# A change to a kernel

A Trainium2 kernel in raw Bass. Each change is traced through the code before it is run; then its result is given, and at the end why.

## The inputs

From the reference program:

~~~python
D_MODEL = 1024
BATCH = 1
SEQ = 256
DEPTH = 2
HEAD_DIM = 64
N_SB_HEADS = 8
N_MOBA_HEADS = 8
N_ATT_HEADS = N_SB_HEADS + N_MOBA_HEADS
ATT_W = N_ATT_HEADS * HEAD_DIM
SB_QBLOCK = 128
MOBA_BLOCK = 256
MOBA_TOPK = 3
MOBA_QBLOCK = 32
N_RET_HEADS = 4
RET_DK = D_MODEL // N_RET_HEADS
RET_DV = 2 * RET_DK
RET_QK_W = N_RET_HEADS * RET_DK
RET_V_W = N_RET_HEADS * RET_DV
RET_CHUNK = 128
D_FF = -(-8 * D_MODEL // 768) * 256
ROPE_THETA = 10000.0
NORM_EPS = 1e-6
GN_EPS = 1e-5
NEG = -1e30
N_EVEN = (DEPTH + 1) // 2
N_ODD = DEPTH // 2
CONV_WIDTH = 512
CONV_GROUPS = 8
CONV_K = 3
MLA_HEADS = 8
MLA_Q_LORA = 256
MLA_KV_LORA = 128
MLA_NOPE = 64
MLA_ROPE = 32
MLA_V = 64
MLA_QK = MLA_NOPE + MLA_ROPE
DIL_PATTERNS = ((128, 1), (512, 4), (2048, 16))
DIL_GROUPS = len(DIL_PATTERNS)
DIL_HEADS = 8
DIL_HEAD_DIM = 64
DIL_WIDTH = DIL_HEADS * DIL_HEAD_DIM
N_BRANCH = 3
Q_BLOCK = 128
EPS = 1e-6
SPLIT_POINTS = tuple(int(v) for v in np.cumsum(SPLIT_SIZES)[:-1])
def setup_inputs(seed=0):
    out = dict(first_inputs(seed))
    for name, value in second_inputs(seed + 1).items():
        if name != "x":
            out[name + "_2"] = value
    return out
def setup_inputs(seed=0):
    import zlib
    import numpy as np
    out = dict(_drawn_inputs(seed))
    spreads = {}
    factors = {'norm_g_2': 2.719,
     'b_gate_2': 2.784,
     'conv_b_2': 6.39,
     'q_a_norm_g_2': 8.0,
     'kv_a_norm_g_2': 8.0,
     'mla_q_norm_g_2': 8.0,
     'mla_k_norm_g_2': 8.0,
     'dil_q_norm_g_2': 8.0,
     'dil_k_norm_g_2': 8.0}
    for name, (base, spread) in spreads.items():
        noise = np.random.default_rng([zlib.crc32(name.encode()), seed]).standard_normal(out[name].shape)
        drawn = base * np.exp(spread * noise) if base else spread * noise
        out[name] = jnp.asarray(drawn.astype(out[name].dtype))
    for name, factor in factors.items():
        out[name] = (out[name] * factor).astype(out[name].dtype)
    return out
~~~

## The kernel

This version passes the check below. Parts that the changes do not touch are left out, as marked.

~~~python
from contextlib import ExitStack
import numpy as np
import concourse.bass as bass
from concourse import mybir
D = 1024
T = 256
P = 128
KT = D // P
HD = 64
D_FF = 2816
FT = D_FF // P
EPS = 1e-6
# ... lines 13 to 34 left out
G_DOWN1 = G_FFN1 + 2 * FT
G_HYB = G_DOWN1 + 8
HYB_TILES = 88 + 24 + 8
G_END = G_HYB + LAYERS2 * HYB_TILES
assert B_HYB % 4 == 0 and HYB_BLOCKS % 4 == 0 and G_HYB % 4 == 0 and HYB_TILES % 4 == 0
C_G0 = 0
C_FINAL = C_G0 + 32
C_RETGN = C_FINAL + 8
C_ADAB = C_RETGN + 16
C_HYB = C_ADAB + 96
L_NORM = 0
L_BGATE = 8
L_CONVW = L_BGATE + 24
L_CONVB = L_CONVW + 12
L_QA = L_CONVB + 4
L_KVA = L_QA + 2
L_DQ = L_KVA + 1
L_DK = L_DQ + 3
LC = L_DK + 3
N_COLS = C_HYB + LAYERS2 * LC
H_BZ, H_DQ, H_DV, H_CZ, H_A = 4, 8, 32, 44, 48
H_MERGE = 64
H_WO = 100
# ... lines 58 to 64 stand in the diff
         "c0", "c1", "c2", "c3", "c4", "c5", "c6", "c7"]
L1_S = len(ATT_S)
L1_T = 8 + 4
L1_O = 8
BESIDE = [[] for _ in range(18)]
for _n in range(H_MERGE - H_CZ):
    BESIDE[0 if _n < 3 else _n - 2 if _n < 12 else _n - 3].append(H_CZ + _n)
TAKEN = [BESIDE[0][:1], BESIDE[0][1:]] + BESIDE[1:17]
TAKEN[9:11] = [TAKEN[9] + TAKEN[10][:1], TAKEN[10][1:]]
ADA_SLOTS = 5
ADA_LATER = 80
RET_PARTS = {}
for _n in range(4):
    for _part, _b in enumerate((31, 32, 33, 35)):
        RET_PARTS.setdefault(_b + 4 * _n, []).insert(0 if _part == 0 else 1, (_n, _part))
ATT_DOTS = sorted([b for b in range(1, 25) if b not in (5, 8, 9, 10, 11, 23)] + [22])
FFN0_DOTS = {}
for _f in range(FT):
    FFN0_DOTS[_f] = [24 + _f + _f // 2] + ([25 + _f + _f // 2] if _f % 2 else [])
DOWN0_DOTS = {b: [57 + n] for n, b in enumerate((0, 1, 2, 4, 6, 8, 10, 12, 14, 16, 18))}
RET_DOTS = [17, 21, 25, 29]
FFN1_DOTS = {_f: [68 + _f] for _f in range(4, 12)}
U_LOW = 320
U_WIDE = T + 2
WEIGHT_TILES = ((256, 640), (0, 384, 128, 512))
PLACES = [((slice(0, T), slice(0, T)), (slice(T, 2 * T), slice(384, 640))),
          ((slice(0, P), slice(T, 384)), (slice(P, T), slice(640, 768)))]
def spans(i):
    return (slice(0, 384), slice(384, 768)) if i >= 8 else (slice(0, P), slice(P, 384))
def by_four(ap):
    return ap.rearrange("p (i r) -> p r i", r=4)
# ... lines 96 to 102 stand in the diff
    def next(self):
        n = self.n
        self.n += 1
        freed = self.base + (n - self.slots + 1 if n >= self.slots else 0)
        return n % self.slots, freed, self.base + n + 1
class Chain:
    def __init__(self, eng, sem):
        self.eng, self.sem, self.n = eng, sem, 0
    def add(self, ins):
        ins.then_inc(self.sem, 1)
        self.n += 1
        return self.n
    def wait(self, n=None):
        self.eng.wait_ge(self.sem, self.n if n is None else n)
    def link(self, ins):
        self.add(ins)
        self.wait()
    def restart(self):
        self.eng.sem_clear(self.sem)
        self.n = 0
def build(nc, a, out):
    fp32 = mybir.dt.float32
    f32r = mybir.dt.float32r
# ... lines 126 to 130 left out
    with ctx:
        def sb(name, shape, dt=fp32, stack=ctx):
            return stack.enter_context(nc.sbuf_tensor(name, shape, dt))
        def sem(name):
            return ctx.enter_context(nc.semaphore(name))
# ... lines 136 to 153 left out
        mark = sb("mark", [P, 40])
        cmask = sb("cmask", [P, 384])
        G = ctx.enter_context(nc.psum_tensor("G", [P, 2, 512], fp32))
        S = ctx.enter_context(nc.psum_tensor("S", [P, 3, 512], fp32))
        Tp = ctx.enter_context(nc.psum_tensor("Tp", [P, 2, 512], fp32))
        O = ctx.enter_context(nc.psum_tensor("O", [P, 512], fp32))
# ... lines 160 to 209 left out
        dist = sb("dist", [P, 768], stack=second)
# ... lines 211 to 213 left out
        dqk = sb("dqk", [P, 24, T], stack=second)
# ... lines 215 to 219 left out
        sn = sb("sn", [P, 2, 1024], stack=second)
        bias = sb("bias", [P, 768], stack=second)
# ... lines 222 to 246 left out
        wuq = sn[:, :, :].rearrange("p a c -> p (a c)")[:, 0:1536].rearrange("p (k n) -> p k n", k=2)
# ... lines 248 to 252 left out
        sqf = sn[:, :, :].rearrange("p a c -> p (a c)")[:, 0:KT * T].rearrange("p (k n) -> p k n", k=KT)
# ... lines 254 to 283 left out
        s_done, s_free = sem("s_done"), sem("s_free")
        t_done, t_free = sem("t_done"), sem("t_free")
        o_done, o_free = sem("o_done"), sem("o_free")
        o_hi = sem("o_hi")
        in_c, in_ones = sem("in_c"), sem("in_ones")
        in_x, in_cols, in_const, in_att = sem("in_x"), sem("in_cols"), sem("in_const"), sem("in_att")
        in_ret, in_hyb, in_small = sem("in_ret"), sem("in_hyb"), sem("in_small")
        ada_first = [sem(f"ada_first{i}") for i in range(8)]
        ada_raw = [sem(f"ada_raw{i}") for i in range(ADA_SLOTS)]
        ada_done = sem("ada_done")
        rows_done, rows_copied = sem("rows_done"), sem("rows_copied")
        cols_done, vec_ready, gain_done = sem("cols_done"), sem("vec_ready"), sem("gain_done")
        silu_col = sem("silu_col")
        silu_c = sem("silu_c")
        cs_wide, cs_copied = sem("cs_wide"), sem("cs_copied")
        rope_ready = sem("rope_ready")
        sb_ln, sb_sp, sb_a = sem("sb_ln"), sem("sb_sp"), sem("sb_a")
        p_ready, pn_ready = sem("p_ready"), sem("pn_ready")
        ah_hi, ah_ready = sem("ah_hi"), sem("ah_ready")
        r_sc, r_pt, r_o, r_of = sem("r_sc"), sem("r_pt"), sem("r_o"), sem("r_of")
        r_sq, r_added, r_norm, r_y, r_hi, r_lo = (sem(n) for n in ("r_sq", "r_added", "r_norm", "r_y", "r_hi", "r_lo"))
        rv_mean, rv_ready = sem("rv_mean"), sem("rv_ready")
        c_ready, cn_ready = sem("c_ready"), sem("cn_ready")
        qk_in, qk_sq, qk_ss, qk_rs, qk_ready = (sem(n) for n in ("qk_in", "qk_sq", "qk_ss", "qk_rs", "qk_ready"))
        d_sq, d_rs, d_norm = sem("d_sq"), sem("d_rs"), sem("d_norm")
# ... lines 309 to 314 stand in the diff
        y_hi, y_lo = sem("y_hi"), sem("y_lo")
        half_done = sem("half_done")
        m_ready, m_hi, m_lo = sem("m_ready"), sem("m_hi"), sem("m_lo")
        lcol_ready = sem("lcol_ready")
        gain0_ready = sem("gain0_ready")
        u_hi, u_lo = sem("u_hi"), sem("u_lo")
        gain_ready = sem("gain_ready")
        shift_hi, shift_lo = sem("shift_hi"), sem("shift_lo")
        un_hi, un_lo = sem("un_hi"), sem("un_lo")
        q_scaled, q_shifted = sem("q_scaled"), sem("q_shifted")
        gate_scaled, gate_silu, up_done = sem("gate_scaled"), sem("gate_silu"), sem("up_done")
        sqf_ready, sqf_summed = sem("sqf_ready"), sem("sqf_summed")
        ra_ready, mf_ready, mf_root = sem("ra_ready"), sem("mf_ready"), sem("mf_root")
        cs_scaled, csq_ready, z_ready = sem("cs_scaled"), sem("csq_ready"), sem("z_ready")
        dve_own, act_own, pool_own = sem("dve_own"), sem("act_own"), sem("pool_own")
        stored = sem("stored")
        def gslot(g):
            return G[:, g % 2, 0:T]
        def entry_gain(l, k):
            c = C_HYB + LC + L_NORM + k
            return cols[:, c:c + 1] if l else gain0[:, k:k + 1]
        def thin(ap):
            return ap.rearrange("p (k c) -> p k c", c=32)
# ... lines 338 to 349 left out
        def _(sp_):
# ... lines 351 to 371 left out
                    sp_.wait_ge(slot_free[g % 4], taken(g))
                sp_.dma_start(out[:, m - 1:m + 1, :], x[:, m - 1:m + 1, :]).then_inc(stored, 16)
            sp_.wait_ge(stored, 16 * KT // 2)
        @block.gpsimd
        def _(pool):
            pool.wait_ge(ada_first[7], 16)
            for r in range(ADA_LATER):
                if r >= ADA_SLOTS:
                    pool.wait_ge(ada_done, r - ADA_SLOTS + 1)
                pool.dma_start(aw[:, r % ADA_SLOTS, :], a["ada"][16 + r]).then_inc(ada_raw[r % ADA_SLOTS], 16)
            pool.wait_ge(t_ready, 33)
            pool.dma_start(bones[:, :], a["bones"]).then_inc(in_hyb, 16)
            pool.dma_start(dist[:, :], a["dist"]).then_inc(in_hyb, 16)
            pool.dma_start(lcs[:, :, :, :], a["lcs"]).then_inc(in_hyb, 16)
            pool.dma_start(rows[:, :, :, :], a["rows"]).then_inc(in_hyb, 16)
            pool.wait_ge(in_hyb, 64)
            for l in range(LAYERS2):
                pool.wait_ge(ss_done, 5 + l)
                pool.dma_start(wuq, a["uq"][l]).then_inc(in_small, 16)
                pool.dma_start(wkv, a["ukv"][l]).then_inc(in_small, 16)
                pool.wait_ge(blk_done, B_HYB + H_DQ + 7 + l * HYB_BLOCKS)
                pool.wait_ge(h_ready, 40 + l * 8)
                for c, o in ((0, 192), (64, 0), (128, T + 192), (192, T)):
# ... lines 395 to 407 stand in the diff
                                           slopes[:, n:n + 1].unsqueeze(2).broadcast_to([P, 2, 64]),
                                           ALU.mult).then_inc(bias_ready, 1)
        @block.tensor
        def _(pe):
            def run(b, g, n_out, k_of, moving, b4=0, g4=0, each_k=None, half=None):
                t = 0
                for m in range(n_out):
                    if g + m >= 2:
                        pe.wait_ge(slot_free[(g + m - 2) % 4], taken(g + m - 2) + g4)
                    o = gslot(g + m)
                    for k in range(k_of):
                        c = t % 8
                        slot = (b + t // 8) % 4
                        if c == 0:
                            pe.wait_ge(w_lo, b + t // 8 + 1 + 4 * b4)
                        if each_k is not None and m == 0:
                            each_k(k)
                        mv = moving(m, k)
                        wh, wl = whi[:, slot, c * P:(c + 1) * P], wlo[:, slot, c * P:(c + 1) * P]
                        pe.matmul(o, wh, mv[:, 0:T], start=(k == 0), stop=False)
                        pe.matmul(o, wh, mv[:, T:2 * T], start=False, stop=False)
                        ins = pe.matmul(o, wl, mv[:, 0:T], start=False, stop=(k == k_of - 1))
                        t += 1
                        if t % 8 == 0:
                            ins.then_inc(blk_done, 1)
                        elif half is not None and k == k_of - 1:
# ... lines 434 to 462 left out
            def run_tokens(b, g, j, b4=0, g4=0, crossed=False):
                for jj, tt in {0: ((0, 0), (0, 1)), 1: ((1, 0), (1, 1)), 2: ((2, 0),), 3: ((3, 0), (2, 1), (3, 1))}[j]:
# ... lines 465 to 483 left out
                    elif jj == 3:
                        ins.then_inc(tok_done, 1)
            def run_two(b, g, base, b4=0, g4=0, src=None, ready=None, second=None):
                src = h if src is None else src
# ... lines 488 to 492 left out
                for k in range(KT):
                    pe.wait_ge(hi_, base + k + 1)
                    for n in range(2):
                        slot = (b + n) % 4
                        for w in (whi, wlo):
                            pe.matmul(o[n], w[:, slot, k * P:(k + 1) * P], src[:, k, 0:T], start=(k == 0 and w is whi),
                                      stop=False)
                for n in range(2):
                    for k in range(KT):
                        if n == 0:
                            pe.wait_ge(lo_, base + k + 1)
                        ins = pe.matmul(o[n], whi[:, (b + n) % 4, k * P:(k + 1) * P], src[:, k, T:2 * T], start=False,
                                        stop=(k == KT - 1))
                    ins.then_inc(blk_done, 1)
            def run_unnormed(b, g, n, src):
# ... lines 508 to 511 left out
                for k in range(KT):
# ... lines 513 to 518 left out
                    for e in range(2):
                        for w in (whi, wlo):
                            pe.matmul(o[e], w[:, (b + e) % 4, k * P:(k + 1) * P], src[:, k, 0:U_WIDE],
                                      start=(k == 0 and w is whi), stop=False)
                for e in range(2):
                    for k in range(KT):
                        if e == 0:
                            pe.wait_ge(un_lo, 8 * n + k + 1)
                        ins = pe.matmul(o[e], whi[:, (b + e) % 4, k * P:(k + 1) * P], src[:, k, U_LOW:U_LOW + U_WIDE],
                                        start=False, stop=(k == KT - 1))
                    ins.then_inc(blk_done, 1)
                for e in (2, 3):
                    to = G[:, (g + e) % 2, 0:U_WIDE]
                    pe.wait_ge(slot_free[(g + e - 2) % 4], taken(g + e - 2))
                    pe.wait_ge(w_lo, b + e + 1)
                    for k in range(KT):
                        wh, wl = (w[:, (b + e) % 4, k * P:(k + 1) * P] for w in (whi, wlo))
                        pe.matmul(to, wh, src[:, k, 0:U_WIDE], start=(k == 0), stop=False)
                        pe.matmul(to, wh, src[:, k, U_LOW:U_LOW + U_WIDE], start=False, stop=False)
                        ins = pe.matmul(to, wl, src[:, k, 0:U_WIDE], start=False, stop=(k == KT - 1))
# ... lines 539 to 553 left out
            def keep_busy(n, bank):
                for _ in range(n):
# ... lines 556 to 583 left out
            def ada_cols(half, vec):
# ... lines 585 to 587 left out
                elif vec:
                    pe.wait_ge(ln_done, 1)
                to = S[:, 2, :] if vec else O
                for m in range(4):
                    ins = pe.matmul(to[:, m:m + 1], adrow[:, vec, m * P:(m + 1) * P], ones[:, 0:1], start=True, stop=True)
# ... lines 593 to 595 left out
            s_ring, t_ring, o_ring = Ring(3), Ring(2), Ring(1)
            def use_s():
                slot, freed, _ = s_ring.next()
                if not (isinstance(freed, int) and freed == 0):
                    pe.wait_ge(s_free, freed)
                return slot
            def use_t():
                slot, freed, _ = t_ring.next()
# ... lines 604 to 606 left out
            def pv_head(odd, parts, ready, bank=None):
                to = O if bank is None else bank
                if not odd and bank is None:
                    _, freed, _ = o_ring.next()
# ... lines 611 to 614 left out
                for n, (v0, v1, p_) in enumerate(parts):
                    pe.matmul(to[o:o + 64, 0:T], v0, p_[:, 0:T], start=(n == 0), stop=False)
                    ins = pe.matmul(to[o:o + 64, P:T], v1, p_[:, T:384], start=False,
# ... lines 618 to 620 left out
            def transposes_p(src):
                slot = use_t()
                for j in range(3):
                    ins = pe.transpose(Tp[:, slot, j * P:(j + 1) * P], src[:, j * P:(j + 1) * P], ident[:, :])
                ins.then_inc(t_done, 1)
# ... lines 626 to 655 left out
            def sb_scores(hh):
                g = 13 + 2 * (hh // 2)
                pe.wait_ge(slot_free[g % 4], taken(g))
                slot = use_s()
# ... lines 660 to 662 left out
                pe.matmul(S[:, slot, T:384], kk[:, P:T], qq[:, P:T], start=True, stop=True).then_inc(s_done, 1)
            def sb_sums(hh):
                slot = use_s()
# ... lines 666 to 668 left out
                pe.matmul(S[:, slot, P:T], ones[:, :], sp[:, hh, T:384], start=False, stop=True).then_inc(s_done, 1)
            def sb_pair(p):
# ... lines 671 to 673 left out
                else:
                    pe.wait_ge(s_free, L1_S)
# ... lines 676 to 679 left out
            def moba_scores(i0):
                slots = [use_s(), use_s()]
                for c0, c1, q0, k1 in ((0, P, 0, P), (P, 384, P, T)):
                    for half in range(2):
                        for e in range(2):
                            g, o = (i0 + e) // 4, 32 * ((i0 + e) % 4)
                            q, kk = mro[o:o + 32, 2 * half + g, q0:q0 + P], mro[o:o + 32, 4 + 2 * half + g, 0:k1]
                            ins = pe.matmul(S[:, slots[e], c0:c1], q, kk, start=(half == 0), stop=(half == 1))
                            if c0 and half:
                                ins.then_inc(s_done, 1)
            for b in range(24):
# ... lines 691 to 703 left out
                elif b >= 4:
# ... lines 705 to 732 left out
            def ret_scores(hh):
# ... lines 734 to 737 left out
                for o, r in ((0, slice(0, T)), (T, slice(P, T))):
# ... lines 739 to 757 left out
            def in_halves(to, w, moving, start):
                for o in (0, P):
                    ins = pe.matmul(to[:, o:o + P], w, moving[:, o:o + P], start=start, stop=True)
                return ins
            def ret_sum(hh):
                slot = use_t()
                pe.wait_ge(r_added, hh + 1)
                if hh == 3:
                    in_halves(Tp[:, slot, 0:T], ones[:, :], sq[:, 4, :], True).then_inc(t_done, 1)
                else:
                    pe.matmul(Tp[:, slot, 0:T], ones[:, :], sq[:, 4, :], start=True, stop=True).then_inc(t_done, 1)
            for b in range(48):
                if b == 0:
                    run_unnormed(B_RET, G_RET, 0, u_ret)
                elif b // 16 == 1:
                    run_tokens(B_RET + b // 4 * 4, G_RET + b // 4 * 4, b % 4)
                elif b == 4:
                    run(B_RET + b, G_RET + b, 1, 8, of_h, each_k=lambda k: pe.wait_ge(h_ready, 16 + k + 1))
                elif b > 4:
                    run(B_RET + b, G_RET + b, 1, 8, of_h)
                if b in RET_PARTS:
                    for hh, part in RET_PARTS[b]:
                        if part == 0:
                            ret_scores(hh)
                        elif part == 1:
                            ret_out(hh)
                        elif part == 3:
# ... lines 785 to 792 left out
            for l in range(LAYERS2):
                b4, g4 = l * (HYB_BLOCKS // 4), l * (HYB_TILES // 4)
                s_ring = Ring(3, L1_S + l * HYB_S)
                t_ring = Ring(2, L1_T + l * HYB_T)
                o_ring = Ring(1, L1_O + l * HYB_O)
                t_base = L1_T + l * HYB_T
                def use_s():
                    slot, freed, _ = s_ring.next()
                    pe.wait_ge(s_free, freed)
                    return slot
                def use_t():
                    slot, freed, _ = t_ring.next()
                    pe.wait_ge(t_free, freed)
                    return slot
                def to_keys(src, at_cols):
                    slot = use_t()
                    for j, c in enumerate(at_cols):
                        ins = pe.transpose(Tp[:, slot, j * P:(j + 1) * P], src[:, c:c + P], ident[:, :])
                    ins.then_inc(t_done, 1)
# ... lines 812 to 843 left out
                def lora_sums(tiles):
# ... lines 845 to 849 left out
                    ins.then_inc(t_done, 1)
                def rotary_key():
# ... lines 852 to 855 left out
                    ins.then_inc(t_done, 1)
                def mla_projections():
                    pe.wait_ge(cn_ready, l + 1)
                    pe.wait_ge(in_small, l * 32 + 32)
                    for tt in range(2):
                        for half in range(2):
                            slot = use_s()
# ... lines 863 to 865 left out
                            ins.then_inc(s_done, 1)
                    for half in range(2):
                        for tt in range(2):
                            slot = use_s()
                            pe.matmul(S[:, slot, :], cF[:, 2, tt * P:(tt + 1) * P], wkv[:, 512 * half:512 * half + 512],
                                      start=True, stop=True).then_inc(s_done, 1)
                def mla_transposes(hh):
# ... lines 873 to 878 left out
                    ins.then_inc(t_done, 1)
                def d_sums(j):
                    slot = use_t()
                    pe.wait_ge(d_sq, l * 24 + j + 2)
                    for n in range(2):
                        for r in (0, 64):
                            c = 64 - r if n else r
                            to = crossed(j) if n else Tp[:, slot, 0:T]
                            ins = pe.matmul(to[c:c + 64, :], bones[r:r + 64, r:r + 64], sq[r:r + 64, (j + n) % 8, :],
                                            start=True, stop=True)
                    ins.then_inc(t_done, 1)
# ... lines 890 to 896 left out
                    if j >= 2 and j % 2 == 0:
                        d_sums(j - 2)
                    if j == 1:
                        lora_sums((0, 1))
                    if j == 2:
                        lora_sums((2,))
                    if j == 3:
                        rotary_key()
                    if j == 5:
                        mla_projections()
                    if j >= 19:
                        mla_transposes(j - 19)
                for j in range(12):
                    if j == 8:
                        pe.wait_ge(hy_ready, l + 1)
                    run_tokens(B_HYB + H_DV + j // 4 * 4, G_HYB + H_DV + j // 4 * 4, j % 4, b4, g4,
                               crossed=j >= 8)
                    if j == 0:
                        d_sums(22)
                    if j < 3:
                        mla_transposes(5 + j)
                def mla_scores(i):
                    slot = use_s()
# ... lines 920 to 944 stand in the diff
                def pair_outs(p):
                    _, freed, _ = o_ring.next()
                    pe.wait_ge(o_free, freed)
                    last = 2 * p + 1
                    n = last + 1 if last < 8 else 8 + 2 * (last - 7)
                    pe.wait_ge(t_free, t_base + (HYB_T - 24 + n))
                    for kt in range(2):
                        for e in range(2):
                            i = 2 * p + e
                            to = O[64 * e:64 * e + 64, 0:T]
                            if i < 8:
                                to, v = to[:, P * kt:T], vm[:, kt, 64 * i:64 * i + 64]
                                w = pt2[:, e, T * kt:T + P * kt]
                            else:
                                v, w = dv[:, kt, 64 * (i - 8):64 * (i - 7)], pt2[:, e, T + T * kt:T + T * (kt + 1)]
                            ins = pe.matmul(to, v, w, start=(kt == 0), stop=(last < 8 and kt == 1))
                    for n in range(4 if last >= 8 else 0):
                        for e in range(2):
                            i = 2 * p + e - 8
                            c = 512 + 512 * (n % 2) + 64 * i
                            ins = pe.matmul(O[64 * e:64 * e + 64, 64 * n:64 * n + 64], dv[:, n // 2, c:c + 64],
                                            pt2[:, e, 64 * n:64 * n + 64], start=False, stop=(n == 3))
                    ins.then_inc(o_done, 1)
                for i in range(17):
                    if i == 0:
                        block1(BESIDE[0][0])
                        for g in range(G_HYB + H_CZ - 4, G_HYB + H_CZ):
                            pe.wait_ge(slot_free[g % 4], taken(g) + g4)
                        pe.wait_ge(t_free, t_base + (HYB_T - 24))
                        pe.wait_ge(d_norm, l * 24 + 24)
                    if i < 8:
# ... lines 976 to 983 stand in the diff
                        block1(j)
                    if i > 8 and i % 2:
                        pair_outs((i - 3) // 2)
                    if i >= 1:
                        pe.wait_ge(weights_ready, l * 16 + i)
                        for tiles in ((0, P, 2 * P),) if i <= 8 else WEIGHT_TILES if i == 16 else WEIGHT_TILES[:1]:
                            to_keys(sn[:, (i - 1) % 2, :], tiles)
                for mm in range(4):
                    for r in range(3):
                        bb, n = B_HYB + H_MERGE + 9 * mm + 3 * r, G_HYB + H_MERGE + 12 * mm + 4 * r
                        run(bb, n, 1, 8, of_h, b4=b4, g4=g4)
                        if mm == 0 and r == 0:
                            pair_outs(7)
                        run(bb + 1, n + 1, 1, 8, of_h, b4=b4, g4=g4)
                        if mm == 0 and r == 0:
                            pe.wait_ge(y_lo, l * 12 + 12)
                            settle()
                        run(bb + 2, n + 2, 2, 4, lambda m, k: yh[:, 4 * ((2 * r + m) % 3) + k, :], b4=b4, g4=g4,
                            half=half_done)
                run_late(B_HYB + H_WO, G_HYB + HYB_TILES - 8, 8, 6, lambda m, k: mh[:, k, :],
                         lambda k: pe.wait_ge(m_lo, l * 8 + k + 1), b4, g4)
        @block.scalar
        def _(act):
# ... lines 1007 to 1018 left out
            def root(n):
                act.wait_ge(ss_done, n + 1)
                act.activation(rstd[:, :], S[:, 2, 0:T], ACT.Ln, bias=EPS, scale=1.0 / D).then_inc(ln_done, 1)
                act.wait_ge(ln_done, n + 1)
                act.activation(rstd[:, :], rstd[:, :], ACT.Exp, scale=-0.5).then_inc(rstd_ready, 1)
            def norm_hi(base_t, base_h, shift, ks=range(KT)):
                for k in ks:
# ... lines 1026 to 1028 left out
                    else:
                        ins = act.activation(h[:, k, 0:T], sq[:, k, :], ACT.Identity, bias=mod[:, shift + k:shift + k + 1])
                    ins.then_inc(hi_ready, 1)
            t_ring = Ring(2)
            def evac_t(dst, n=384, scale=1.0):
                slot, _, done = t_ring.next()
                act.wait_ge(t_done, done)
# ... lines 1036 to 1053 left out
            for half in range(2):
# ... lines 1055 to 1064 left out
                for k in range(4 * half, 4 * half + 4):
                    act.wait_ge(t_ready, k + 1)
                    act.activation(h[:, k, 0:T], sq[:, k, :], ACT.Identity, bias=mod[:, k:k + 1]).then_inc(hi_ready, 1)
# ... lines 1068 to 1070 left out
            def softplus_part(g2):
                z2 = zs[:, 2 * g2:2 * g2 + 2, :]
                s2 = sp[:, 2 * g2:2 * g2 + 2, :]
                act.wait_ge(s_free, ATT_S.index(f"z{2 * g2 + 1}") + 1)
                chain.link(act.activation(s2, z2, ACT.Abs))
                chain.link(act.activation(s2, s2, ACT.Exp, scale=-1.0))
                act.activation(s2, s2, ACT.Ln, bias=1.0).then_inc(sb_ln, 1)
            def sb_weights(hh):
                act.wait_ge(s_free, ATT_S.index(f"c{hh}") + 1)
# ... lines 1080 to 1083 left out
            def moba_exps(i):
                act.wait_ge(s_free, ATT_S.index(f"m{i}") + 1)
                for qt, r in ((0, slice(0, P)), (1, slice(P, 384))):
                    ins = act.activation(pr[:, i % 2, r], pr[:, i % 2, r], ACT.Exp, scale=-1.0,
                                         bias=mn[:, i % 2, qt:qt + 1], accum_out=rs[:, i % 2, qt:qt + 1])
# ... lines 1089 to 1152 left out
            def raw_out(b, g, n, dst):
                src = S[:, 0, :] if n == 1 else G[:, (g + n) % 2, :]
                act.wait_ge(blk_done, b + n + 1)
                act.activation(scol[:, n:n + 1], src[:, T:T + 1], ACT.Copy)
                act.activation(dst, src[:, 0:T], ACT.Copy).then_inc(slot_free[(g + n) % 4], 1)
# ... lines 1158 to 1191 left out
            def shift(b):
                act.wait_ge(q_scaled, b + 1)
                act.activation(rqk[:, b, :], rqk[:, b, :], ACT.Identity, bias=scol[:, b:b + 1]).then_inc(q_shifted, 1)
            def ret_part(hh, part):
# ... lines 1196 to 1204 left out
                elif part == 3:
                    slot, _, done = t_ring.next()
                    act.preload_act_table_set(LNEXP)
                    act.wait_ge(t_done, done)
                    act.activation(rstd[:, :], Tp[:, slot, 0:T], ACT.Ln, bias=GN_EPS, scale=1.0 / 512).then_inc(t_free, 1)
# ... lines 1210 to 1213 left out
            for b in range(4, 48):
# ... lines 1215 to 1222 left out
                elif b < 32:
# ... lines 1224 to 1245 left out
            for q in range(2):
                act.wait_ge(gate_scaled, q + 1)
                act.activation(sg[:, q, :], sg[:, q, :], ACT.Silu, bias=scol[:, 2 * q:2 * q + 1]).then_inc(gate_silu, 1)
# ... lines 1249 to 1273 left out
            for l in range(LAYERS2):
                b4, g4 = l * (HYB_BLOCKS // 4), l * (HYB_TILES // 4)
                t_ring = Ring(2, L1_T + l * HYB_T)
                s_base = L1_S + l * HYB_S
                def wait_t():
                    slot, _, done = t_ring.next()
                    act.wait_ge(t_done, done)
# ... lines 1281 to 1288 left out
                def raw_out(j):
                    done(j)
                    dst = (cF[:, 0, :], cF[:, 1, :], kpT, cF[:, 2, :])[j] if j < 4 else bz[:, j - 4, :]
                    src = S[:, 0, 0:T] if j == 1 else gslot(G_HYB + j)
                    freed(act.activation(dst, src, ACT.Copy), j)
# ... lines 1294 to 1303 left out
                if l == 0:
                    chain.link(act.activation(at[:, 2, :], S[:, 2, 0:T], ACT.Ln, bias=EPS, scale=1.0 / D))
# ... lines 1306 to 1309 left out
                    chain.link(act.activation(at[:, 3, :], at[:, 3, :], ACT.Ln, bias=EPS, scale=1.0 / D))
                    act.activation(at[:, 3, :], at[:, 3, :], ACT.Exp, scale=-0.5).then_inc(mf_root, 1)
                else:
                    chain.link(act.activation(rstd[:, :], S[:, 2, 0:T], ACT.Ln, bias=EPS, scale=1.0 / D))
# ... lines 1314 to 1326 left out
                def lora_root(n, width):
                    slot = wait_t()
                    act.activation(cr[:, n, :], Tp[:, slot, 0:T], ACT.Ln, bias=EPS, scale=1.0 / width).then_inc(t_free, 1)
                    act.wait_ge(t_free, L1_T + l * HYB_T + t_ring.n)
# ... lines 1331 to 1335 left out
                def d_root(j):
# ... lines 1337 to 1340 left out
                    act.activation(at[:, c, :], Tp[:, slot, 0:T], ACT.Ln, bias=EPS, scale=1.0 / HD)
                    act.activation(at[0:64, c + 1, :], crossed(j)[64:128, :], ACT.Ln, bias=EPS, scale=1.0 / HD)
                    act.activation(at[64:128, c + 1, :], crossed(j)[0:64, :], ACT.Ln, bias=EPS,
                                   scale=1.0 / HD).then_inc(t_free, 1)
                    act.wait_ge(t_free, L1_T + l * HYB_T + t_ring.n)
# ... lines 1346 to 1349 left out
                for j in range(24):
# ... lines 1351 to 1353 left out
                    freed(act.activation(dqk[:, j, :], dq, ACT.Copy), H_DQ + j)
# ... lines 1355 to 1366 left out
                    if j == 9:
                        act.wait_ge(qk_ss, l + 1)
                        chain.link(act.activation(s32[:, :], s32[:, :], ACT.Ln, bias=EPS, scale=1.0 / 96))
# ... lines 1370 to 1372 left out
                def values_out(grp, tt):
                    g = G_HYB + H_DV + 4 * grp
                    if grp == 0:
                        evac_tokens(g, dv[:, :, 0:512], tt)
                        return
                    for half in range(2):
                        n, r = 2 * half + tt, slice(64 * half, 64 * half + 64)
                        kt, c = (tt, 512 + 512 * half) if grp == 1 else (half ^ tt, 1024 - 512 * half)
# ... lines 1381 to 1398 left out
                def exps(i):
                    s = i % 2
                    if i < 8:
                        act.wait_ge(s_free, s_base + score_uses(i))
# ... lines 1403 to 1406 left out
                    for qt, r in enumerate(spans(i)):
                        ins = act.activation(sn[:, s, r], sn[:, s, r], ACT.Exp, scale=-1.0,
                                             bias=low[:, qt:qt + 1], accum_out=rs2[:, s, qt:qt + 1])
                    ins.then_inc(p_ready, 1)
                def y_split(idx, ready, src):
                    act.wait_ge(*ready)
                    act.activation(yh[:, idx, 0:T], src, ACT.Copy).then_inc(y_hi, 1)
                def head_block(j):
# ... lines 1415 to 1418 left out
                    elif kind == 0:
                        freed(act.activation(at[:, 0, :], gslot(G_HYB + j), ACT.Copy), j)
                    elif kind == 3:
# ... lines 1422 to 1444 left out
                for mm in range(4):
                    for q in range(9):
                        j = H_MERGE + 9 * mm + q
                        done(j)
                        if q % 3 < 2:
# ... lines 1450 to 1452 left out
                            freed(act.activation(th[:, pair, :], gslot(G_HYB + n), ACT.Tanh, scale=0.5,
                                                 bias=hb[:, col:col + 1]), n)
# ... lines 1455 to 1468 left out
                assert t_ring.n == HYB_T
        @block.vector
        def _(dve):
# ... lines 1472 to 1511 left out
            s_ring = Ring(3)
            def wait_s():
                slot, _, done = s_ring.next()
                dve.wait_ge(s_done, done)
                return slot
# ... lines 1517 to 1561 left out
            def minus_sums(hh):
                slot = wait_s()
                dve.tensor_tensor(zs[:, hh, :], zs[:, hh, :], S[:, slot, 0:384], ALU.subtract).then_inc(s_free, 1)
# ... lines 1565 to 1568 left out
            def moba_minima(i):
                slot = wait_s()
                if i >= 2:
                    dve.wait_ge(t_done, 0 + i - 1)
                for qt, r in ((0, slice(0, P)), (1, slice(P, 384))):
                    ins = dve.tensor_tensor_reduce(out=pr[:, i % 2, r], in0=S[:, slot, r], in1=cmask[:, r], scale=1.0,
                                                   scalar=3e38, op0=ALU.add, op1=ALU.min,
                                                   accum_out=mn[:, i % 2, qt:qt + 1])
                ins.then_inc(s_free, 1)
# ... lines 1578 to 1584 left out
            for b in range(25):
# ... lines 1586 to 1600 left out
                if b in (15, 17, 19, 21):
                    for hh in (b - 15, b - 14):
                        slot = wait_s()
                        dve.tensor_tensor(zs[:, hh, :], S[:, slot, 0:384], sbm[:, :], ALU.add).then_inc(s_free, 1)
# ... lines 1605 to 1721 left out
            def ret_part(hh, part):
# ... lines 1723 to 1726 left out
                elif part == 2:
# ... lines 1728 to 1730 left out
                elif part == 3:
# ... lines 1732 to 1836 left out
            for l in range(LAYERS2):
                b4, g4 = l * (HYB_BLOCKS // 4), l * (HYB_TILES // 4)
                s_ring = Ring(3, L1_S + l * HYB_S)
# ... lines 1840 to 1846 left out
                def wait_s():
                    slot, _, d_ = s_ring.next()
                    dve.wait_ge(s_done, d_)
                    return slot
# ... lines 1851 to 1913 left out
                def mla_in():
                    for tt in range(2):
                        for half in range(2):
                            slot = wait_s()
                            dve.tensor_copy(qk[:, 0, tt, 384 * half:384 * half + 384], S[:, slot, 0:384])\
                               .then_inc(s_free, 1)
                    for tt in range(2):
                        slot = wait_s()
                        dve.tensor_copy(qk[:, 1, tt, :].rearrange("p (h c) -> p h c", c=96)[:, :, 0:64],
                                        S[:, slot, :].rearrange("p (h c) -> p h c", c=64)).then_inc(s_free, 1)
                    for tt in range(2):
                        slot = wait_s()
                        dve.tensor_copy(vm[:, tt, :], S[:, slot, :]).then_inc(s_free, 1)
                    dve.wait_ge(t_free, L1_T + l * HYB_T + 4)
# ... lines 1928 to 1963 left out
                def d_norm_tile(j):
# ... lines 1965 to 1967 left out
                    dve.scalar_tensor_tensor(out=dqk[:, j, :], in0=dqk[:, j, :], scalar=gain, in1=at[:, j % 4, :],
                                             op0=ALU.mult, op1=ALU.mult).then_inc(d_norm, 1)
                for j in range(24):
                    next_lo(H_DQ + j)
                    if j >= 3:
                        d_norm_tile(j - 3)
                    if j == 3:
                        lora_gain()
                    if j == 5:
                        mla_in()
                    if j == 8:
                        mla_sums()
                    if j == 11:
                        mla_scale()
                    if j == 12:
                        dve.wait_ge(in_hyb, 64)
                        mla_gain()
                    if j in (14, 16):
                        mla_rope(j // 2 - 7)
                    if j >= 20:
                        z_scale(j - 20)
                for j in range(12):
                    if j < 3:
                        d_norm_tile(21 + j)
                    next_lo(H_DV + j)
                    if 3 <= j <= 6:
# ... lines 1994 to 2016 stand in the diff
                    dve.wait_ge(p_ready, 8 + l * 16 + i + 1)
                    chain.link(dve.reciprocal(rj[:, s, :], rs2[:, s, :]))
                    for qt, r in enumerate(spans(i)):
                        ins = dve.tensor_scalar(sn[:, s, r], sn[:, s, r], rj[:, s, qt:qt + 1], None, ALU.mult)
                    ins.then_inc(weights_ready, 1)
                y_n = [0]
                def y_split(idx, src):
                    y_n[0] += 1
                    dve.wait_ge(y_hi, l * 12 + y_n[0])
                    dve.tensor_tensor(yh[:, idx, T:2 * T], src, yh[:, idx, 0:T], ALU.subtract).then_inc(y_lo, 1)
                def head_block(j):
                    n = G_HYB + j
                    if j < H_A:
                        dve.wait_ge(tanh_ready, l * 12 + (4 + j - H_CZ + 1))
                        freed(dve.scalar_tensor_tensor(out=cz[:, j - H_CZ, :], in0=cz[:, j - H_CZ, :], scalar=1.0,
                                                       in1=gslot(n), op0=ALU.add, op1=ALU.mult), j)
                        next_lo(j)
                        return
                    t, kind = (j - H_A) // 4, (j - H_A) % 4
                    if kind == 1:
                        done(j)
                        dve.wait_ge(slot_free[(n - 1) % 4], taken(n - 1) + g4)
                        freed(dve.tensor_tensor(by_four(ua[:, 2:2 + T]), in_fours(gslot(n)), in_fours(at[:, 0, :]), ALU.mult), j)
# ... lines 2040 to 2058 left out
                def pair_gate(p):
                    z = bz[:, p, :] if p < 4 else cz[:, p - 4, :]
                    dve.wait_ge(o_done, L1_O + l * 8 + p + 1)
                    to, o = hpair[:, :], O[:, 0:T]
                    if p < 4:
                        to, o, z = in_fours(to), by_four(o), by_four(z)
                    dve.scalar_tensor_tensor(out=to, in0=o, scalar=0.5, in1=z, op0=ALU.mult,
# ... lines 2066 to 2126 left out
                assert s_ring.n == HYB_S
def tables():
# ... lines 2129 to 2132 left out
    dist = (qpos[None, :] + r[:, None]) - kpos[None, :]
    t = {"ident": np.eye(P, dtype=f), "ones": np.ones((P, P), f)}
    t["cmask"] = np.where(dist >= 0, 0, MASKED).astype(f)
# ... lines 2136 to 2141 left out
    def near(far, d, back):
        return np.where((far >= 0) & (far % d == 0) & (far // d <= back), far, MASKED)
    wide = [near(rows_[e][:, None] - q.reshape(-1)[None, :], DIL[0], N_BACK[0]) for e in range(2)]
    half = r[:, None] // 64 == r[None, :] // 64
    both = [np.where(half, near(rows_[e][:, None] - own[0, e][None, :], DIL[1], N_BACK[1]),
                     near(rows_[e][:, None] - own[1, e][None, :], DIL[2], N_BACK[2])) for e in range(2)]
    t["dist"] = np.concatenate(wide + both, axis=1).astype(f)
# ... lines 2149 to 2155 left out
        return (np.arange(T, dtype=f)[:, None] * inv[None, :]).astype(f)
# ... lines 2157 to 2180 left out
def lay_out(i):
# ... lines 2182 to 2196 left out
    by_tile = np.concatenate([512 * g + HD * head + np.arange(HD) for head, g in units])
# ... lines 2198 to 2245 left out
~~~

## The check

Each version is built for the chip and then run in the instruction-level simulator with its race detector on. The run must end, and the outputs must be finite and agree with the reference within bounds. A version can fail by a data race, a semaphore race, a deadlock, NaN or inf, wrong values, a read of memory that it has not written, or a refusal by the build. The simulator fills memory that was never written with NaN and refuses most reads of bytes that still belong to an earlier tile.

## Change 1, to the kernel above

~~~diff
--- before.py
+++ after.py
@@ -58,7 +58,7 @@
 DIL = (1, 4, 16)
 N_BACK = (128, 128, 128)
 SLOPES = [2.0 ** (-8.0 * (n + 1) / 24) for n in range(24)]
-HYB_S = 4 + 4 + 8 + 16
+HYB_S = 4 + 4 + 8 + 12
 HYB_T = 2 + 1 + 12 + 8 + 8 + 16
 HYB_O = 8
 ATT_S = ["m0", "m1", "m2", "m3", "z0", "z1", "m4", "m5", "z2", "z3", "m6", "m7", "z4", "z5", "z6", "z7",
@@ -96,7 +96,7 @@
 def in_fours(ap):
     return ap.rearrange("p (r i) -> p r i", r=4)
 def score_uses(i):
-    return 8 + min(i + 1, 8) + 2 * max(0, i - 7)
+    return 8 + i + 1
 class Ring:
     def __init__(self, slots, base=0):
         self.slots, self.base, self.n = slots, base, 0
@@ -309,6 +309,7 @@
         mj_ready = sem("mj_ready")
         bias_ready = sem("bias_ready")
         hy_ready = sem("hy_ready")
+        near_first, near_read = sem("near_first"), sem("near_read")
         weights_ready = sem("weights_ready")
         tanh_ready = sem("tanh_ready")
         a_ready = sem("a_ready")
@@ -395,13 +396,15 @@
                     ins = pool.tensor_copy(hy[:, :, c:c + 64], h[:, :, o:o + 64])
                 ins.then_inc(hy_ready, 1)
                 for head in range(8):
-                    taken_s = L1_S + l * HYB_S + (score_uses(7 + head) if head else 1)
-                    pool.wait_ge(s_free, taken_s - 1)
+                    used, p = L1_S + l * HYB_S + score_uses(7), (head - 1) // 2
+                    far, near = (t[:, 512:768].rearrange("p (q c i) -> p q c i", q=2, c=2) for t in (bias, dist))
+                    pool.wait_ge(s_free, used + 3 * p + (1 if head % 2 else 2) if head else used - score_uses(7))
                     pool.tensor_tensor(bias[:, 0:512], dist[:, 0:512], slopes[:, head:head + 1].broadcast_to([P, 512]),
                                        ALU.mult).then_inc(bias_ready, 1)
-                    if head:
-                        pool.wait_ge(s_free, taken_s)
-                    far, near = (t[:, 512:768].rearrange("p (q c i) -> p q c i", q=2, c=2) for t in (bias, dist))
+                    if head % 2:
+                        pool.wait_ge(near_read, l * 4 + p + 1)
+                    elif head:
+                        pool.wait_ge(s_free, used + 3 * p + 3)
                     for c in range(2):
                         n = 8 + 8 * c + head
                         pool.tensor_tensor(far[:, :, c, :], near[:, :, c, :],
@@ -920,25 +923,34 @@
                     q, kk = qkT[:, i, 0:T], qkT[:, i, T:2 * T]
                     pe.matmul(S[:, slot, P:384], q[:, P:T], kk, start=True, stop=True)
                     pe.matmul(S[:, slot, 0:P], q[:, 0:P], kk[:, 0:P], start=True, stop=True).then_inc(s_done, 1)
-                def dil_scores(head):
-                    p, e = head // 2, head % 2
-                    far, near = 64 * e, 64 - 64 * e
-                    slots = [use_s(), use_s()]
-                    for qt in range(2):
-                        for a_ in range(2):
-                            q0 = qt * P + 64 * a_
-                            ins = pe.matmul(S[64 * a_:64 * a_ + 64, slots[0], PLACES[0][qt][0]],
-                                            dqk[far:far + 64, 3 * p + 2 * e, q0:q0 + 64],
-                                            dqk[far:far + 64, 12 + 3 * p + 2 * e, 0:T], start=True, stop=True)
+                def dil_scores(p):
+                    slots = [use_s() for _ in range(3)]
+                    near_to = (S[:, slots[2], 0:T], S[:, slots[2], T:2 * T])
+                    far_to = (S[:, slots[0], :], S[:, slots[1], :])
+                    def wide(e, qt):
+                        r, t = slice(64 * e, 64 * e + 64), 3 * p + 2 * e
+                        for c in (0, 64):
+                            q0 = qt * P + c
+                            ins = pe.matmul(far_to[e][c:c + 64, PLACES[0][qt][0]], dqk[r, t, q0:q0 + 64], dqk[r, 12 + t, 0:T],
+                                            start=True, stop=True)
                         if qt:
                             ins.then_inc(s_done, 1)
-                        for t, swap in ((3 * p + e, 0), (3 * p + 1 + e, 1)):
-                            for a_ in range(2):
-                                q0, c = qt * P + 64 * a_, qt * P + 64 * (a_ ^ swap)
-                                keys = dqk[near:near + 64, 12 + t, q0:q0 + 64]
-                                ins = pe.matmul(S[64 * a_:64 * a_ + 64, slots[1], c:c + 64],
-                                                dqk[near:near + 64, t, q0:q0 + 64], keys, start=True, stop=True)
-                    ins.then_inc(s_done, 1)
+                    def narrow(e):
+                        r = slice(64 - 64 * e, 128 - 64 * e)
+                        for qt in range(2):
+                            for t, swap in ((3 * p + e, 0), (3 * p + 1 + e, 1)):
+                                for a_ in range(2):
+                                    q0, c = qt * P + 64 * a_, qt * P + 64 * (a_ ^ swap)
+                                    ins = pe.matmul(near_to[e][64 * a_:64 * a_ + 64, c:c + 64], dqk[r, t, q0:q0 + 64],
+                                                    dqk[r, 12 + t, q0:q0 + 64], start=True, stop=True)
+                        ins.then_inc(s_done if e else near_first, 1)
+                    wide(0, 0)
+                    narrow(0)
+                    wide(0, 1)
+                    wide(1, 0)
+                    wide(1, 1)
+                    pe.wait_ge(near_first, l * 4 + p + 1)
+                    narrow(1)
                 def third_group(i):
                     if i > 8:
                         to_keys(sn[:, (i - 1) % 2, :], WEIGHT_TILES[1])
@@ -976,8 +988,8 @@
                         mla_scores(i)
                     else:
                         third_group(i - 1)
-                        if i < 16:
-                            dil_scores(i - 8)
+                        if i < 16 and i % 2 == 0:
+                            dil_scores(i // 2 - 4)
                     if i in (3, 5, 7):
                         pair_outs((i - 3) // 2)
                     for j in BESIDE[i][1 if i == 0 else 0:]:
@@ -1994,23 +2006,34 @@
                         z_gate(j - 3)
                     if l == 0 and j >= 4:
                         x_normed(j - 4)
+                uses = []
                 def minima(i):
                     s = i % 2
+                    if i < 8 or s == 0:
+                        uses[:] = [s_ring.next() for _ in range(1 if i < 8 else 3)]
+                    p = l * 4 + (i - 8) // 2
+                    if i >= 8 and s:
+                        dve.wait_ge(t_done, L1_T + l * HYB_T + HYB_T - 16 + 2 * (i - 9))
                     for grp in range(2 if i >= 8 else 1):
-                        slot = wait_s()
+                        slot, _, made = uses[2 if grp else s if i >= 8 else 0]
+                        dve.wait_ge(s_done, made)
+                        src, word = S[:, slot, T * s if grp else 0:], s_ring.n - 1 - (grp + s if i >= 8 else 0)
                         if i >= 8:
                             dve.wait_ge(bias_ready, l * 24 + 3 * (i - 8) + (3 if grp else 1))
                             add = bias[:, 512 * grp:]
                         else:
                             add = cmask[:, :]
-                        dve.memset(mark[:, s_ring.n - 1:s_ring.n], 0.0)
+                        dve.memset(mark[:, word:word + 1], 0.0)
                         for qt, (r, to) in enumerate(PLACES[grp] if i >= 8 else zip(spans(i), spans(i))):
-                            ins = dve.tensor_tensor_reduce(out=sn[:, s, to], in0=S[:, slot, r], in1=add[:, r], scale=1.0,
+                            ins = dve.tensor_tensor_reduce(out=sn[:, s, to], in0=src[:, r], in1=add[:, r], scale=1.0,
                                                            scalar=3e38, op0=ALU.add, op1=ALU.min,
                                                            accum_out=mn2[:, s, qt, grp:grp + 1])
-                        ins.then_inc(s_free, 1)
+                        ins.then_inc(near_read if grp and s == 0 else s_free, 1)
                     if i >= 8:
-                        dve.wait_ge(s_free, L1_S + l * HYB_S + s_ring.n)
+                        if s:
+                            dve.wait_ge(s_free, L1_S + l * HYB_S + s_ring.n)
+                        else:
+                            dve.wait_ge(near_read, p + 1)
                         dve.tensor_reduce(out=mj[:, s, :], in_=mn2[:, s, :, :], op=ALU.min, axis=AX).then_inc(mj_ready, 1)
                 def normalise(i):
                     s = i % 2
~~~

### Trace

1. Hunks in order.
- `HYB_S` goes from 32 to 28 uses of the three banks of `S` per layer.
- `score_uses(i)` becomes `8 + i + 1`.
- Semaphores `near_first` and `near_read` are new.
- Pool's `bias` loop gets new thresholds on `s_free` and waits on `near_read`.
- PE: `dil_scores(p)` scores two heads in three banks, with both near halves in one bank.
- PE calls it only for even `i` from 8 to 14.
- DVE: `minima` draws three ring uses per pair, indexes `mark` by `word`, waits `t_done` for odd `i`, and increments `near_read` for the even head's near group.

2. Do the ring counts agree? PE in a layer: `mla_projections` makes 4 + 4 uses, `mla_scores` 8, and four pairs make 3 each, so 28. DVE: `mla_in` takes 4 + 2 + 2, units 0 to 7 take one each, and units 8, 10, 12 and 14 take three each, also 28. `assert s_ring.n == HYB_S` holds. `score_uses(0)` is 9 and `score_uses(7)` is 16, as the old formula gave. ACT's printed call sits under `if i < 8`, where the values are unchanged. ACT's wait for `i >= 8` is in left-out lines; `mj_ready` still gets one increment per unit.

3. Slots for pair 0 are uses n = 16, 17, 18, hence banks 1, 2, 0. Pair 1 has n = 19, 20, 21 and pair 3 has n = 25, 26, 27, the same banks. `use_s` waits for n − 2 releases: pair 0 for 14, 15, 16; pair 1 for 17, 18, 19; pair 3 for 23, 24, 25. The release count means "this bank" only if releases come in ring order. DVE: even unit, grp 0 increments `s_free` for the first use. Its grp 1 goes to `near_read`. Odd unit, grp 0 releases the second use and grp 1 the third. The order matches. The near bank is released only after both heads have read it.

4. Do the `s_done` increments name the right banks? `wide(0, 1)` gives the first (`if qt`), `wide(1, 1)` the second, and `narrow(1)` the third (`s_done if e else near_first`). DVE waits `made` of `uses[2 if grp else s]`. Unit 8 grp 0 waits base + 17, grp 1 base + 19; unit 9 grp 0 waits base + 18. Even unit 8's near half therefore waits for both `narrow` calls. No DVE read of the near bank overlaps a PE write. DVE may read bank 1 while PE writes banks 2 and 0, which are different banks.

5. Could PE collide with itself? Row tiles: `wide(0, ...)` reads partitions 0 to 63, `narrow(0)` 64 to 127, `wide(1, ...)` 64 to 127, `narrow(1)` 0 to 63. The Trainium skill's PSUM page says two TensorE writes from different row tiles of one tiling mode into one bank and quadrant collide. `narrow(0)` and `narrow(1)` do share bank 0 with different row tiles. The last matmul of `narrow(0)` increments `near_first`, and `pe.wait_ge(near_first, l * 4 + p + 1)` stands before `narrow(1)`. Matmuls complete in program order, so that covers all eight. Targets p = 0..3 give 1..4, then 5..8 in the next layer; only this instruction increments it. Each far bank sees one row tile only.

6. Written bits: every matmul has `start=True, stop=True`, so a later start clears bits over the near bank but leaves the first head's data. No accumulation is open. Columns: far writes 0:256 and 256:512; near writes c:c + 64 inside 0:256 or 256:512. Both stay in 2 KiB, and all 128 partitions are covered by the two halves.

7. Are the operands the same? For head 2p + e the old far index was `3 * p + 2 * e` on rows 64e; `wide` uses the same, with `12 + t` for keys. `narrow` uses rows 64 − 64e, tiles `3p + e` and `3p + 1 + e`, and the same swap. `i // 2 - 4` gives 0, 1, 2, 3 for i = 8, 10, 12, 14. DVE reads `S[:, slot, T * s if grp else 0:]`: for unit 9 grp 1 that is 256:512, and `PLACES[1]` takes 0:128 and 128:256 within it, matching `near_to[1]`. One PSUM input per instruction, fp32, into SBUF: legal.

8. `sn[:, s]` was protected by `s_done` following the transposes. Even units keep this: `third_group(i - 1)` transposes unit i − 2 before the pair's scores. Unit 9's scores now come in trip 8, before unit 7 is transposed. Does the new wait cover it? Attention transposes start at HYB_T − 24; units 0 to 7 take one each, later units two each. Unit 9 waits HYB_T − 16, which includes unit 7. Unit 11 waits HYB_T − 12: units 8 and 9 in full, the last being `third_group(10)` in trip 11. Unit 15 waits HYB_T − 4, through unit 13. All exact. `t_done` is incremented by PE alone.

9. Pool overwriting `bias`. Head 0 waits `used - score_uses(7)`, the layer base, which for l = 1 means all 28 earlier releases. Head 1: used + 1 is unit 8's far read; `near_read` 1 is its near read. Head 2: p = 0, used + 2 is unit 9's far read, then used + 3 its near read. Head 3: p = 1, used + 4 and `near_read` 2. Head 7: used + 10 and `near_read` 4. `bias_ready` still gives 3 per head, fitting DVE's targets of +1 and +3.

10. Is there a cycle? In trip 8 PE now needs release 16, which is unit 7's minimum; that depends on trip 7 scores and earlier transposes. In trip 10 PE needs both reads of unit 9, which need unit 7's transposes (end of trip 8), and head 1's bias, which needs unit 8's reads. In trip 12, unit 11 needs `third_group(10)` from trip 11. All point backwards. DVE's driving loop is left out. Its old `minima(9)` already needed trip 9's scores, which followed unit 7's transposes, so the new wait asks for no later PE point. `TAKEN[11]` is `BESIDE[10]`, finished before trip 12.

11. The old end-of-unit wait on `s_free` is split. An even unit waits `near_read` p + 1 with p = l * 4 + pair, then reduces `mn2`. The waited instruction is the last of four on a FIFO engine, so the grp 0 accumulations are covered, just as the unincremented qt 0 instruction is. An odd unit waits all 19 + 3p releases.

12. `mark` words: for pair 0, n = 19, so the sequence is 18, 17, then 17, 16. Word 17 is written twice. Is that an unordered rewrite? Between them stands `dve.wait_ge(near_read, p + 1)`, met by a later DVE instruction than the first memset. The largest word is 27, below 40.

13. Weighing: no fault follows from the printed lines. The riskiest new access is the odd unit's write of `sn[:, 1]`, whose scores are finished two transposes early; `dve.wait_ge(t_done, ...)` closes it, with the shared near bank next, closed by `near_first`. Residual risk lies in the left-out DVE loop and ACT's wait for units 8 and up. The forecast is a pass.

Verdict before the run: it passes the check (chance of passing: 88 in 100).

### Result

The version passed the check. It also gave the right result on a Trainium2 chip.

## Why change 1 passed

A near version failed with a data race:

~~~text
RaceCondition: Single-core race (core 0)
WRITE(sn) without proper synchronization with prior op READ(sn) which is PE instruction #6919, but this WRITE is only synchronized with PE instructions through #6892.
Prior Instruction I-6546 :  PE Matmult wait:S[t_free]>=45 out=[dt.float32@Tp_set:[[1024, 128], [1, 128]]] in=[dt.float32@ident_set:[[128, 128], [1, 128]], dt.float32@sn_set+1024:[[2048, 128], [1, 128]]] start_tensor_calc=True stop_tensor_calc=True is_transpose=True tile_size=(128, 128) tile_position=(0, 0) 
[cut]
~~~

From that version to this one:

~~~diff
--- before.py
+++ after.py
@@ -2013,4 +2013,6 @@
                         uses[:] = [s_ring.next() for _ in range(1 if i < 8 else 3)]
                     p = l * 4 + (i - 8) // 2
+                    if i >= 8 and s:
+                        dve.wait_ge(t_done, L1_T + l * HYB_T + HYB_T - 16 + 2 * (i - 9))
                     for grp in range(2 if i >= 8 else 1):
                         slot, _, made = uses[2 if grp else s if i >= 8 else 0]
~~~

The dangerous place is the odd unit's overwrite of `sn[:, 1]`. `dil_scores(p)` now makes both heads' scores in the even trip. Unit 11's scores are therefore made in trip 10, while unit 9's last transposes, `to_keys(sn[:, (i - 1) % 2, :], WEIGHT_TILES[1])`, come in trip 11. `s_done` no longer proves that `sn` has been read.

The kept line is `dve.wait_ge(t_done, L1_T + l * HYB_T + HYB_T - 16 + 2 * (i - 9))`. With `L1_T` 12 and `HYB_T` 47, unit 11 in layer 0 waits for 47. Twenty-three transpose uses precede attention, units 0 to 7 take 8, units 8 and 9 take 4: 12 + 35 = 47.

The near version lacks only that wait. Its printed matmul waits `t_free` >= 45, which is the 35th use, and reads `sn_set+1024` at tile 0, the first tile of `WEIGHT_TILES[1]`. That is unit 9's second group. The racing write is likely unit 11's `tensor_tensor_reduce`, covered only by the trip 10 scores. The message does not name the writer. The deciding rule, that a write must be ordered after another engine's read, comes from the message; the counts come from the code.

In the old code, unit 11's own scores followed `third_group(10)` in trip 11, so `s_done` gave the protection.

The trace in hindsight. Step 8 decided it: it asked what replaced the `s_done` protection, and its targets recount correctly, through units 7, 9 and 13 for units 9, 11 and 15. One detail of step 8 is false for unit 8: `third_group(7)` transposes nothing, because its body stands under `if i > 8`; unit 6 is transposed at the end of trip 7, which still comes before the pair's scores, so the conclusion for even units holds. Step 13 is false in "scores are finished two transposes early" as a statement for every odd unit: it is one for unit 9 (unit 7 has a single transpose use) and two for units 11, 13 and 15. Steps 10 and 13 left DVE's driving loop and ACT's wait for units 8 and up open; the pass settles these for the simulator, and the correct chip run agrees. The printed lines do not show why the near run reported this read rather than unit 7's. The ring counts, `near_first`, `bias` thresholds and `mark` words recount as written.

To carry over. When score production for two units is moved into one earlier step, check each buffer whose reuse was ordered only by those scores following its last read, and count any replacement wait through that last read.
